# A change to a kernel

A Trainium2 kernel in Tile for eight cores. Each change is traced through the code before it is run; then its result is given, and at the end why.

## The inputs

From the reference program:

~~~python
D_MODEL = 1024
BATCH = 1
SEQ = 512
DEPTH = 2
CTX_LEN = 256
GRID_W = 64
Q_BLOCK = 128
ROPE_THETA = 10000.0
EPS = 1e-6
F_GROUPS = 4
F_GROUP_DIM = 128
F_WIDTH = F_GROUPS * F_GROUP_DIM
MLA_HEADS = 8
MLA_Q_RANK = 256
MLA_KV_RANK = 256
MLA_NOPE_DIM = 64
MLA_ROPE_DIM = 32
MLA_QK_DIM = MLA_NOPE_DIM + MLA_ROPE_DIM
MLA_V_DIM = 64
MLA_WIDTH = MLA_HEADS * MLA_V_DIM
GQA_HEADS = 8
GQA_KV_HEADS = 2
GQA_GROUP = GQA_HEADS // GQA_KV_HEADS
GQA_HEAD_DIM = 64
GQA_WIDTH = GQA_HEADS * GQA_HEAD_DIM
GQA_KV_WIDTH = GQA_KV_HEADS * GQA_HEAD_DIM
N_BRANCHES = 3
D_FF = 4 * D_MODEL
N_MOD = 6
KV_COLS = MLA_KV_RANK + MLA_ROPE_DIM + 2 * GQA_KV_WIDTH
KV_SPLITS = (MLA_KV_RANK, MLA_KV_RANK + MLA_ROPE_DIM, MLA_KV_RANK + MLA_ROPE_DIM + GQA_KV_WIDTH)
REST_SPLITS = (F_WIDTH, F_WIDTH + MLA_Q_RANK, F_WIDTH + MLA_Q_RANK + GQA_WIDTH)
IN_COLS = KV_COLS + F_WIDTH + MLA_Q_RANK + GQA_WIDTH + N_BRANCHES * D_MODEL
kernel_name = "hybrid_fourier_mla_gqa_dit_prefix"
def setup_float32(seed: int = 0) -> dict:
    key = jax.random.key(0)
    ks = iter(jax.random.split(key, 32))
    def nrm(shape, scale):
        return jax.random.normal(next(ks), shape, jnp.float32) * scale
    def gain(shape):
        return 1.0 + nrm(shape, 0.02)
    L, D = DEPTH, D_MODEL
    beta = (8.0 * DEPTH) ** -0.25
    return {
        "x": nrm((BATCH, SEQ, D), 1.0),
        "c": nrm((BATCH, D), 1.0),
        "ctx": nrm((BATCH, CTX_LEN, D), 1.0),
        "c_ctx": nrm((D,), 1.0),
        "w_ada": nrm((L, D, N_MOD * D), 0.5 * D ** -0.5),
        "b_ada": nrm((L, N_MOD * D), 0.01),
        "w_in": nrm((L, D, IN_COLS), D ** -0.5),
        "b_gate": nrm((L, N_BRANCHES * D), 0.01),
        "mla_q_g": gain((L, MLA_Q_RANK)),
        "mla_kv_g": gain((L, MLA_KV_RANK)),
        "w_uq": nrm((L, MLA_Q_RANK, MLA_HEADS * MLA_QK_DIM), MLA_Q_RANK ** -0.5),
        "w_uk": nrm((L, MLA_KV_RANK, MLA_HEADS * MLA_NOPE_DIM), MLA_KV_RANK ** -0.5),
        "w_uv": nrm((L, MLA_KV_RANK, MLA_HEADS * MLA_V_DIM), MLA_KV_RANK ** -0.5),
        "gqa_q_g": gain((L, GQA_HEAD_DIM)),
        "gqa_k_g": gain((L, GQA_HEAD_DIM)),
        "w_fo": nrm((L, F_WIDTH, D), F_WIDTH ** -0.5),
        "w_mo": nrm((L, MLA_WIDTH, D), MLA_WIDTH ** -0.5),
        "w_go": nrm((L, GQA_WIDTH, D), GQA_WIDTH ** -0.5),
        "w_o": nrm((L, D, D), beta * D ** -0.5),
        "ln1_g": gain((L, D)),
        "ln1_b": nrm((L, D), 0.02),
        "w1": nrm((L, D, D_FF), D ** -0.5),
        "w2": nrm((L, D_FF, D), beta * D_FF ** -0.5),
        "ln2_g": gain((L, D)),
        "ln2_b": nrm((L, D), 0.02),
    }
def setup_float32(seed=0):
    import zlib
    import numpy as np
    out = dict(_drawn_inputs(seed))
    spreads = {}
    factors = {'ctx': 8.0,
     'c_ctx': 5.103,
     'b_ada': 6.855,
     'b_gate': 8.0,
     'mla_q_g': 8.0,
     'mla_kv_g': 8.0,
     'w_uq': 8.0,
     'w_uk': 8.0,
     'w_uv': 2.696,
     'gqa_q_g': 8.0,
     'gqa_k_g': 8.0,
     'w_go': 2.734}
    for name, (base, spread) in spreads.items():
        noise = np.random.default_rng([zlib.crc32(name.encode()), seed]).standard_normal(out[name].shape)
        drawn = base * np.exp(spread * noise) if base else spread * noise
        out[name] = __import__('jax').numpy.asarray(drawn.astype(out[name].dtype))
    for name, factor in factors.items():
        out[name] = (out[name] * factor).astype(out[name].dtype)
    return out
def setup_inputs():
    return {k: jnp.asarray(v).astype(jnp.bfloat16) for k, v in setup_float32(0).items()}
~~~

## The kernel

This version passes the check below. Parts that the changes do not touch are left out, as marked.

~~~python
import numpy as np
import concourse.bass as bass
import concourse.tile as tile
from concourse import mybir
F32 = mybir.dt.float32
F16 = mybir.dt.float16
BF = mybir.dt.bfloat16
AF = mybir.ActivationFunctionType
OP = mybir.AluOpType
AX = mybir.AxisListType
CORE = ("core_a", "core_b", "hbm")
GROUPS = [list(range(8))]
NT = 96
EPS = 1e-6
ALPHA = 4.0 ** 0.25
def input_shard_spec():
    return {
        "x": (None, CORE, None),
        "ctx": (None, CORE, None),
        "w1": (None, None, CORE),
        "w2": (None, CORE, None),
        "w_ada": (None, None, CORE),
        "b_ada": (None, CORE),
    }
def _rope_tables():
    rows = np.repeat(np.arange(8), 64).astype(np.float64)
    cols = np.tile(np.arange(64), 8).astype(np.float64)
    def ang(d):
        n = d // 4
        fr = 10000.0 ** (-np.arange(n) / n)
        return np.concatenate([rows[:, None] * fr, cols[:, None] * fr], axis=-1)
# ... lines 32 to 41 left out
def _dft():
    def cs(n):
        i = np.arange(n)
        a = 2 * np.pi * ((i[:, None] * i[None, :]) % n) / n
        return np.cos(a) / np.sqrt(n), -np.sin(a) / np.sqrt(n)
    cd, sd = cs(128)
    dfeat = np.concatenate([cd, -sd], axis=1)
    c5, s5 = cs(512)
    c2, s2 = cs(256)
    fx = np.stack([c5, s5]).reshape(2, 8, 4, 16, 512).transpose(1, 3, 2, 0, 4).reshape(128, 4, 2, 512)
    fc = np.stack([c2, s2]).reshape(2, 8, 2, 16, 256).transpose(1, 3, 2, 0, 4).reshape(128, 2, 2, 256)
    return dfeat.astype(np.float16), fx.astype(np.float16), fc.astype(np.float16)
def kernel(tc, ins, outs):
    nc = tc.nc
    V, S, G, T, Y = nc.vector, nc.scalar, nc.gpsimd, nc.tensor, nc.sync
# ... lines 57 to 64 left out
    pid = Y.partition_id()
    def a2a_many(pairs, pattern="R P S F -> S P R F", kind="rearrange", sizes=None):
        dsts = [p[0] for p in pairs]
        with tc.collective(replica_groups=GROUPS, shared_outs=dsts, sems=1) as cc:
            (recv,) = cc.sems
            inc = 0
            for dst, src, *own in pairs:
                inc += cc.remote_dma_broadcast_einops(dst, src, remote_sem=recv,
                                                      **(own[0] if own else {kind: pattern, "sizes": sizes}))
            cc.wait_inc(recv, inc, acquire=dsts)
    def a2a(dst, src, *a, **k):
        a2a_many([(dst, src)], *a, **k)
    dep = mybir.DependencyInfo(mybir.DependencyClass.Sync, mybir.DependencyReason.DATA)
# ... lines 78 to 80 left out
    def hold(m):
        gate[:] = [m] * window[0]
    def wload(o, i):
        d = Y.dma_start(out=o, in_=i)
        if gate:
            tc.add_manual_dep(d.ins, gate.pop().ins.name, dep, reason="loads stay out of the exchange's way")
        if len(chain) >= window[0]:
            tc.add_manual_dep(d.ins, chain[-window[0]].ins.name, dep, reason="paced weight loads")
        chain.append(d)
    def wload_k(o, i, per=1):
        n = o.shape[1]
        for k in range(0, n, per):
            wload(o[:, k:k + per], i[:, k:k + per])
    def allg(dst, src, pattern="R p f -> S p R f"):
        a2a(dst, src, pattern, "repeat")
    with tc.sbuf_pool(name="const", bufs=1) as cp, \
# ... lines 97 to 99 left out
        def big(shape, dt=BF):
            return bigp.tile(shape, dt, name="bigw", tag="bigw")
        def ps2(shape, dt=F32):
            return pp.tile(shape, dt, name="ps2", tag="ps2", bufs=2)
        def ps1(shape, dt=F32):
            return pp.tile(shape, dt, name="ps1", tag="ps1", bufs=4)
        x = wp.tile([NT, 1024], F32, name="x0", tag="xres", bufs=2)
        xin = wp.tile([NT, 1024], BF, name="xin", tag="phase_small")
        Y.dma_start(out=xin[0:64, :], in_=ins["x"][0, :, :])
        crow = cp.tile([16, 128], BF, name="crow")
        S.dma_start(out=crow[0:8, :], in_=ins["c"][0, :].rearrange("(k p) -> k p", k=8))
        S.dma_start(out=crow[8:16, :], in_=ins["c_ctx"][:].rearrange("(k p) -> k p", k=8))
        S.dma_start(out=xin[64:96, :], in_=ins["ctx"][0, :, :])
        i32 = cp.tile([128, 128], F32, name="i32")
        G.dma_start(out=i32[:], in_=c_i32[:, :])
        brow = cp.tile([12, 128], BF, name="brow")
        bgrow = cp.tile([6, 128], BF, name="bgrow")
        adaw = {}
        def load_ada(l):
            adaw[l] = big([128, 8, 6, 128])
            wload_k(adaw[l][:], ins["w_ada"][l, :, :].rearrange("(k p) (j c) -> p k j c", p=128, j=6), 2)
# ... lines 121 to 126 left out
        i16 = cp.tile([128, 128], F16, name="i16")
        G.dma_start(out=i16[:], in_=c_i16[:, :])
        i16x = cp.tile([128, 128], F16, name="i16x")
        G.tensor_scalar(out=i16x[:], in0=i16[:], scalar1=16.0, scalar2=None, op0=OP.mult)
        ia = cp.tile([NT, NT], F32, name="ia")
        G.tensor_scalar(out=ia[:], in0=i32[0:NT, 0:NT], scalar1=ALPHA, scalar2=None, op0=OP.mult)
        rope = cp.tile([NT, 2, 96], F32, name="rope")
        Y.dma_start(out=rope[:], in_=c_rope[bass.ds(pid, 1), :, :, :].rearrange("o t a b -> (o t) a b"))
        dft_d = cp.tile([128, 256], F16, name="dft_d")
        dft_x = cp.tile([128, 4, 2, 512], F16, name="dft_x")
        dft_c = cp.tile([128, 2, 2, 256], F16, name="dft_c")
        epst = cp.tile([128, 1], F32, name="epst")
        V.memset(epst[:], EPS)
        e16 = cp.tile([16, 128], F32, name="e16")
        th0 = S.activation(out=e16[:], in_=crow[:], func=AF.Tanh, scale=0.5)
        pl = S.preload_act_table_set("natural_log_exp_and_others")
        tc.add_manual_dep(pl.ins, th0.ins.name, dep, reason="table after the tanh")
        region = tc.manual_schedule(engines={mybir.EngineType.DVE})
        region.__enter__()
        V.scalar_tensor_tensor(out=e16[:], in0=e16[:], scalar=1.0, in1=crow[:], op0=OP.add, op1=OP.mult)
        pc = ps1([128, 16])
        T.transpose(pc[:, 0:16], e16[:], i32[0:16, 0:16])
        sc_f = cp.tile([128, 16], F32, name="sc_f")
        sb = cp.tile([128, 18], F32, name="sb")
        V.tensor_scalar(out=sc_f[:, 0:16], in0=pc[:, 0:16], scalar1=0.5, scalar2=None, op0=OP.mult)
        sc_m = cp.tile([128, 2, 8, 2], BF, name="sc_m")
        scv = sc_f[:, 0:16].rearrange("p (q k) -> p k q", q=2)
        V.tensor_copy(out=sc_m[:, 0], in_=scv)
        V.tensor_tensor(out=sc_m[:, 1], in0=scv, in1=sc_m[:, 0], op=OP.subtract)
        V.tensor_copy(out=x[:], in_=xin[:])
        region.__exit__(None, None, None)
        def biases():
            bf_ = cp.tile([12, 128], F32, name="bf_")
            bgf = cp.tile([6, 128], F32, name="bgf")
            G.tensor_copy(out=bf_[:], in_=brow[:])
            G.tensor_copy(out=bgf[:], in_=bgrow[:])
            pb = ps1([128, 18])
            T.transpose(pb[:, 0:12], bf_[:], i32[0:12, 0:12])
            T.transpose(pb[:, 12:18], bgf[:], i32[0:6, 0:6])
            V.tensor_copy(out=sb[:, 0:12], in_=pb[:, 0:12])
            V.tensor_scalar(out=sb[:, 12:18], in0=pb[:, 12:18], scalar1=0.5, scalar2=None, op0=OP.mult)
# ... lines 168 to 170 left out
        def ada_mod(l):
            w = adaw[l]
            own = wp.tile([128, 6, 2], F32, name="ownT", tag="adaownT", bufs=2)
# ... lines 174 to 186 left out
            allm = wp.tile([128, 6, 8, 2], F32, name="modT", tag="modT", bufs=2)
# ... lines 188 to 193 left out
        def ada_gain(l, j):
            gb = wp.tile([128, 8, NT], F32, name="gb", tag="wa")
            for q, (a, b) in enumerate(((0, 64), (64, 96))):
                S.copy(out=gb[:, :, a:b], in_=modT[l, j][:, :, q:q + 1].broadcast_to([128, 8, b - a]))
            gm = wp.tile([NT, 8, 128], F32, name="gmod", tag="gmod%d" % j)
            for half in range(2):
                p = ps1([NT, 4, 128])
                for k in range(4):
                    T.transpose(p[:, k, :], gb[:, half * 4 + k, :], i32[:])
                S.copy(out=gm[:, half * 4:half * 4 + 4, :], in_=p[:])
            gmod[l, j] = gm
        def h8(ap, half):
            return ap[:, half * 4:(half + 1) * 4, :]
        def stats(xt, R):
            st = wp.tile([NT, 2, 6], F32, name="st", tag="st", bufs=2)
            for i in range(2):
                marks["stats"] = V.bn_stats(out=st[R, i, :], in_=xt[i][R, :])
            mv = wp.tile([NT, 2], F32, name="mv", tag="mv", bufs=2)
            V.bn_aggr(out=mv[R], in_=st[R])
            r = wp.tile([NT, 1], F32, name="rstd", tag="rstd", bufs=4)
            S.activation(out=r[R], in_=mv[R, 1:2], func=AF.Ln, bias=epst[R, :])
            S.activation(out=r[R], in_=r[R], func=AF.Exp, scale=-0.5)
            return mv, r
        def modulate(p, k0, o, sc, sh, parts):
            n = p.shape[1]
            for q, (a, b) in enumerate(parts):
                V.tensor_tensor(out=o[:, :, a:b], in0=p[:, :, a:b],
                                in1=sc[:, k0:k0 + n, q:q + 1].broadcast_to([128, n, b - a]), op=OP.mult)
            return [(a, b, sh[:, k0:k0 + n, q:q + 1].broadcast_to([128, n, b - a])) for q, (a, b) in enumerate(parts)]
        ada_mod(0)
        def load_norm(l, n):
            t = []
            for nm in "gb":
                w = wp.tile([NT, 1024], BF, name="ln" + nm, tag="ln" + nm)
                wload(w[:], ins["ln%d_%s" % (n, nm)][l:l + 1, :].broadcast_to([NT, 1024]))
                t.append(w)
            return t
        def layer(l, x):
# ... lines 232 to 250 left out
            wU = wUG[:, 0:3584].rearrange("p (k c) -> p k c", k=2)
            wG = wUG[:, 3584:3584 + 3072].rearrange("p (k b c) -> p k b c", k=8, b=3)
            for c0, nm, n in ((0, "w_uq", 768), (768, "w_uk", 512), (1280, "w_uv", 512)):
                wload(wU[:, :, c0:c0 + n], ins[nm][l, :, :].rearrange("(k p) c -> p k c", p=128))
            if not last:
                wload_k(wB[:, :, 288:800], win[:, :, 544:1056], 2)
            gv = wp.tile([NT, 640], BF, name="gv", tag="gv")
# ... lines 258 to 260 left out
            G.dma_start(out=gv[:, 576:640], in_=ins["gqa_k_g"][l:l + 1, :].broadcast_to([NT, 64]))
            if last:
                hold(marks["stats"])
            for b in range(3):
                wload(wG[:, :, b, :], win[:, :, 1824 + b * 1024:2848 + b * 1024][:, :, bass.ds(pid * 128, 128)])
            window[0] = 2
            if l == 0:
                G.dma_start(out=dft_d[:], in_=c_df[:, :])
            def rows64(nm, r):
                return ins[nm][l, r * 64:(r + 2) * 64, :].rearrange("(r p) c -> p r c", p=64)
            wGF = big([128, 8, 1024])
            def load_gf():
                if l == 0:
                    window[0] = 3
                    hold(marks["mpack"])
                    wload(dft_x[:, 0:2], c_fx[:, 0:2, :, :])
                    wload(dft_x[:, 2:4], c_fx[:, 2:4, :, :])
                    wload(dft_c[:], c_fc[:, :, :, :])
                    hold(marks["th"])
                else:
                    hold(marks["hh"])
                for r in range(0, 8, 2):
                    wload(wGF[0:64, r:r + 2, :], rows64("w_go", r))
                    wload(wGF[64:128, r:r + 2, :], rows64("w_fo", r))
            with tc.sbuf_pool(name="attn%d" % l, bufs=1) as ap:
                h = wp.tile([NT, 1024], F32, name="h", tag="wa")
                mv, r = stats([x[:, 0:512], x[:, 512:1024]], slice(0, NT))
                hh = ap.tile([128, 8, NT], F16, name="hh")
                hl = ap.tile([128, 8, NT], F16, name="hl")
# ... lines 290 to 293 left out
                for half in range(2):
                    p = ps1([128, 4, NT])
                    for j in range(4):
                        k = half * 4 + j
                        T.transpose(p[:, j, :], h[:, k * 128:(k + 1) * 128], i32[0:NT, 0:NT])
                    hm = ap.tile([128, 4, NT], F32, name="hm", tag="t9" if half else "t4")
                    for a, b, sh in modulate(p, half * 4, hm, modT[l, 1], modT[l, 0], [(0, 64), (64, 96)]):
                        V.tensor_tensor(out=hm[:, :, a:b], in0=hm[:, :, a:b], in1=sh, op=OP.add)
                    marks["hh"] = S.copy(out=hh[:, half * 4:half * 4 + 4, :], in_=hm[:])
                    V.tensor_tensor(out=hl[:, half * 4:half * 4 + 4, :], in0=hm[:],
                                    in1=hh[:, half * 4:half * 4 + 4, :], op=OP.subtract)
                ntg = 64 if last else NT
                hA = ap.tile([128, 8, 8, ntg], F16, name="hA")
                def gather_h():
                    allg(hA[:], hh[:, :, 0:ntg], "R p k t -> S p R k t") if last else \
                        allg(hA[:].rearrange("p r k t -> p r (k t)"), hh[:].rearrange("p k t -> p (k t)"))
                gather_h()
                if last:
                    load_gf()
                def proj(p, w, c0, n, two):
                    srcs = (hh, hl) if two else (hh,)
                    tot = 8 * len(srcs)
                    i = 0
                    for s in srcs:
                        for k in range(8):
                            T.matmul(p, s[:, k, :], w[:, k, c0:c0 + n], start=i == 0, stop=i == tot - 1)
                            i += 1
                cn = ap.tile([NT, 512], F32, name="cn", tag="t5")
                sq = ap.tile([NT, 512], F32, name="sq", tag="t2")
                pq = ps1([NT, 256])
                proj(pq[:], wA, 0, 256, True)
                pkv = ps1([NT, 288])
                proj(pkv[:], wB, 0, 288, True)
                ss = ap.tile([NT, 2], F32, name="ss")
                S.activation(out=sq[:, 0:256], in_=pq[:], func=AF.Square, scale=1.0 / 16, accum_out=ss[:, 0:1])
                S.activation(out=sq[:, 256:512], in_=pkv[:, 0:256], func=AF.Square, scale=1.0 / 16,
                             accum_out=ss[:, 1:2])
                rs = ap.tile([NT, 2], F32, name="rs")
                S.activation(out=rs[:], in_=ss[:], func=AF.Ln, bias=epst[0:NT, :])
                S.activation(out=rs[:], in_=rs[:], func=AF.Exp, scale=-0.5)
                nw = ap.tile([NT, 2], F32, name="nw")
                V.tensor_tensor(out=nw[:], in0=rs[:], in1=rs[:], op=OP.mult)
                V.scalar_tensor_tensor(out=nw[:], in0=ss[:], scalar=EPS, in1=nw[:], op0=OP.add, op1=OP.mult)
                V.tensor_scalar(out=nw[:], in0=nw[:], scalar1=-0.5, scalar2=1.5, op0=OP.mult, op1=OP.add)
                V.tensor_tensor(out=rs[:], in0=rs[:], in1=nw[:], op=OP.mult)
                V.tensor_scalar(out=rs[:, 0:1], in0=rs[:, 0:1], scalar1=96.0 ** -0.5, scalar2=None, op0=OP.mult)
                V.scalar_tensor_tensor(out=cn[:, 0:256], in0=pq[:], scalar=rs[:, 0:1], in1=gv[:, 0:256],
                                       op0=OP.mult, op1=OP.mult)
                V.scalar_tensor_tensor(out=cn[:, 256:512], in0=pkv[:, 0:256], scalar=rs[:, 1:2],
                                       in1=gv[:, 256:512], op0=OP.mult, op1=OP.mult)
                kr = ap.tile([NT, 32], F32, name="kr")
                krt = ap.tile([NT, 2, 32], F32, name="krt")
                V.tensor_tensor(out=krt[:], in0=pkv[:, 256:288].unsqueeze(1).broadcast_to([NT, 2, 32]),
                                in1=rope[:, :, 0:32], op=OP.mult)
                V.tensor_tensor(out=kr[:, 0:16], in0=krt[:, 0, 0:16], in1=krt[:, 1, 16:32], op=OP.subtract)
                V.tensor_tensor(out=kr[:, 16:32], in0=krt[:, 1, 0:16], in1=krt[:, 0, 16:32], op=OP.add)
                NG = 3 if hi2 else 2
                GP = 128 if hi2 else 64
                GD = BF if hi2 else F16
                gpack = ap.tile([128, 8, 3, NT], GD, name="gpack", tag="t6")
                gk = ap.tile([128, 8, 2, NT], GD, name="gk")
                gqx = ap.tile([128, 8, 64], GD, name="gqx")
                gqc = ap.tile([128, 8, 32], GD, name="gqc")
                pg = ps1([NT, 8, 64])
                proj(pg[:], wA, 256, 512, hi2)
                pk = ps1([NT, 256])
                if hi2:
                    proj(pk[:, 0:128], wA, 768, 128, True)
# ... lines 362 to 364 left out
                gt = ap.tile([NT, 2, 2, 64], F32, name="gt")
# ... lines 366 to 369 left out
                y = ap.tile([NT, 10, 64], F32, name="gy", tag="t1")
                ya = ap.tile([NT, 10, 64], F32, name="gya", tag="t2")
                yb = ap.tile([NT, 10, 64], F32, name="gyb", tag="t3")
                ss10 = ap.tile([NT, 10], F32, name="ss10")
                S.activation(out=ya[:, 0:8, :], in_=pg[:], func=AF.Square, scale=0.125)
                S.activation(out=ya[:, 8:10, :], in_=pk[:, 0:128].rearrange("p (a b) -> p a b", a=2),
                             func=AF.Square, scale=0.125)
                V.reduce_sum(out=ss10[:], in_=ya[:], axis=AX.X)
                S.activation(out=ss10[:], in_=ss10[:], func=AF.Ln, bias=epst[0:NT, :])
                S.activation(out=ss10[:], in_=ss10[:], func=AF.Exp, scale=-0.5)
                V.tensor_tensor(out=y[:, 0:8, :], in0=pg[:],
                                in1=ss10[:, 0:8].unsqueeze(2).broadcast_to([NT, 8, 64]), op=OP.mult)
# ... lines 382 to 388 left out
                V.tensor_tensor(out=y[:, :, 0:32], in0=ya[:, :, 0:32], in1=yb[:, :, 32:64], op=OP.subtract)
                V.tensor_tensor(out=y[:, :, 32:64], in0=yb[:, :, 0:32], in1=ya[:, :, 32:64], op=OP.add)
                vpack = ap.tile([NT, 8, 196], F16, name="vpack")
                fpack = ap.tile([NT, 8, 128], F16, name="fpack")
                vall = ap.tile([128, 6, 196], F16, name="vall")
                fall = ap.tile([128, 6, 128], F16, name="fall")
                for c0 in (64, 194):
                    V.memset(vpack[:, :, c0:c0 + 2], 1.0)
                for a in range(2):
                    S.copy(out=vpack[:, a * 4:a * 4 + 4, 130:194],
                           in_=pk[:, 128 + 64 * a:192 + 64 * a].unsqueeze(1).broadcast_to([NT, 4, 64]))
                def f_proj():
                    pf = ps2([128, 4, NT])
                    for j in range(4):
                        for k in range(8):
                            T.matmul(pf[:, j, :], wB[:, k, 288 + j * 128:288 + (j + 1) * 128], hh[:, k, :],
                                     start=k == 0, stop=k == 7)
                    ft = ap.tile([128, 4, NT], F16, name="ft")
                    S.copy(out=ft[:], in_=pf[:])
                    return ft
                def f_dft(ft):
                    pab = ps2([NT, 4, 256])
                    for j in range(4):
                        T.matmul(pab[:, j, :], ft[:, j, :], dft_d[:], start=True, stop=True)
                    for ab in range(2):
                        (S.copy if ab else V.tensor_copy)(
                            out=fpack[:, :, 64 * ab:64 * ab + 64].rearrange("p (g h) c -> p g h c", h=2),
                            in_=pab[:, :, ab * 128:(ab + 1) * 128].rearrange("p g (h c) -> p g h c", h=2))
                gsm = ap.tile([128, 8, ntg], F32, name="gsm")
                gso = ap.tile([128, 2, 8, ntg], F16, name="gso", tag="t9")
                gth = [ap.tile([128, 8, ntg], F32 if b == 1 else F16, name="gth%d" % b) for b in range(3)]
                gsend = [gso[:, 0], gsm[:], gso[:, 1]]
                def gate_of(b):
                    for q0, q1 in [(0, 64)] if last else [(0, 64), (64, 96)]:
                        p = ps1([128, 8, q1 - q0])
                        for k in range(8):
                            T.matmul(p[:], wG[:, k, b, :], hA[:, :, k, q0:q1], start=k == 0, stop=k == 7)
                        marks["th"] = S.activation(out=gsend[b][:, :, q0:q1], in_=p[:], func=AF.Tanh, scale=0.5,
                                                   bias=sb[:, 12 + 3 * l + b:13 + 3 * l + b])
                ch = ap.tile([128, 4, NT], F16, name="ch")
                cl = ap.tile([128, 4, NT], F16, name="cl")
                def lat_t():
                    pt = ps1([128, 4, NT])
                    for j in range(4):
                        T.transpose(pt[:, j, :], cn[:, j * 128:(j + 1) * 128], i32[0:NT, 0:NT])
                    S.copy(out=ch[:], in_=pt[:])
                    V.tensor_tensor(out=cl[:], in0=pt[:], in1=ch[:], op=OP.subtract)
                def up(p, c0, n, kk0, parts_, two=True):
                    for i, sp in ((0, ch), (1, cl)):
                        if i in parts_ and (two or i == 0):
                            for k in range(2):
                                T.matmul(p, sp[:, kk0 + k, :], wU[:, k, c0:c0 + n], start=i == 0 and k == 0,
                                         stop=i == int(two) and k == 1)
                def up_v():
                    puv = ps1([NT, 8, 64])
                    up(puv[:], 1280, 512, 2, (0, 1), hi2)
                    S.copy(out=vpack[:, :, 0:64], in_=puv[:])
                    if hi2:
                        V.tensor_tensor(out=vpack[:, :, 66:130], in0=puv[:], in1=vpack[:, :, 0:64], op=OP.subtract)
                    else:
                        V.memset(vpack[:, :, 66:130], 0.0)
                    a2a_many([(vall[:], vpack[:])], "R (t p) S f -> S (R p) t f", sizes={"t": 6})
                qf = ap.tile([NT, 8, 96], F32, name="qf", tag="t4")
                kf = ap.tile([NT, 8, 96], F32, name="kf", tag="t5")
                pu = {}
                def up_qk(parts_):
                    if 0 in parts_:
                        pu["q"] = ps2([NT, 2, 512])
                        pu["k"] = ps1([NT, 8, 64])
                    puq, puk = pu["q"], pu["k"]
                    for a in range(2):
                        up(puq[:, a, 0:384], a * 384, 384, 0, parts_)
                    up(puk[:], 768, 512, 2, parts_)
                    if 1 not in parts_:
                        return
                    ra = ap.tile([NT, 8, 32], F32, name="ra")
                    rb = ap.tile([NT, 8, 32], F32, name="rb")
                    pqv = puq[:, :, 0:384].rearrange("p a (b d) -> p a b d", b=4)
                    for a in range(2):
                        sl = slice(a * 4, a * 4 + 4)
                        S.copy(out=qf[:, sl, 0:64], in_=pqv[:, a, :, 0:64])
                        for dst, cs in ((ra, 0), (rb, 1)):
                            V.tensor_tensor(out=dst[:, sl, :], in0=pqv[:, a, :, 64:96],
                                            in1=rope[:, cs, 0:32].unsqueeze(1).broadcast_to([NT, 4, 32]), op=OP.mult)
                    V.tensor_tensor(out=qf[:, :, 64:80], in0=ra[:, :, 0:16], in1=rb[:, :, 16:32], op=OP.subtract)
                    V.tensor_tensor(out=qf[:, :, 80:96], in0=rb[:, :, 0:16], in1=ra[:, :, 16:32], op=OP.add)
                    S.copy(out=kf[:, :, 0:64], in_=puk[:])
                    S.copy(out=kf[:, :, 64:96], in_=kr[:].unsqueeze(1).broadcast_to([NT, 8, 32]))
                def gqa_t():
                    pkt = ps1([64, 2, NT])
                    for hd in range(2):
                        T.transpose(pkt[:, hd, :], y[:, 8 + hd, :], i32[0:NT, 0:NT])
# ... lines 481 to 499 left out
                    pairs = [(gqx[gr], gpack[gr, :, 0, 0:64]),
                             (gk[gr, :, 0:NG - 1, :].rearrange("p r s t -> p r (s t)"),
                              gpack[gr, :, 1:NG, :].rearrange("p r s t -> p r (s t)"))]
                    if not last:
                        pairs.append((gqc[gr], gpack[gr, :, 0, 64:96]))
                    a2a_many(pairs)
                mpack = ap.tile([NT, 8, 4, NT], BF, name="mpack", tag="t7")
                mk = ap.tile([NT, 8, 2, NT], BF, name="mk")
                mqx = ap.tile([NT, 2, 8, 64], BF, name="mqx")
                mqc = ap.tile([NT, 2, 8, 32], BF, name="mqc")
                def mla_t(src, sl):
                    p = ps2([NT, 2, 512])
                    for hd in range(8):
                        T.transpose(p[:, hd // 4, (hd % 4) * NT:(hd % 4 + 1) * NT], src[:, hd, :], i32[0:NT, 0:NT])
                    for a in range(2):
                        pv = p[:, a, 0:384].rearrange("p (b t) -> p b t", b=4)
                        marks["mpack"] = S.copy(out=mpack[:, a * 4:a * 4 + 4, sl, :], in_=pv)
                        V.tensor_tensor(out=mpack[:, a * 4:a * 4 + 4, sl + 1, :], in0=pv,
                                        in1=mpack[:, a * 4:a * 4 + 4, sl, :], op=OP.subtract)
                def mla_send():
                    pairs = [(mqx[:, i], mpack[:, :, i, 0:64]) for i in range(2)]
                    pairs.append((mk[:].rearrange("p r s t -> p r (s t)"),
                                  mpack[:, :, 2:4, :].rearrange("p r s t -> p r (s t)")))
                    if not last:
                        pairs += [(mqc[:, i], mpack[:, :, i, 64:96]) for i in range(2)]
                    a2a_many(pairs)
                with tc.manual_schedule(engines={mybir.EngineType.PE}):
                    if last:
                        ft = f_proj()
                        lat_t()
                        gate_of(1)
                        up_v()
                        up_qk((0, 1))
                        gqa_t()
                        gate_of(0)
                        mla_t(kf, 2)
                        mla_t(qf, 0)
                        f_dft(ft)
                    else:
# ... lines 539 to 544 left out
                        mla_t(qf, 0)
                        gate_of(1)
                        f_dft(ft)
                        gate_of(0)
                    mla_send()
                def gate_send():
                    pl = S.preload_act_table_set("natural_log_exp_and_others")
                    tc.add_manual_dep(pl.ins, marks["th"].ins.name, dep, reason="table after the tanh")
                    a2a_many([(fall[:], fpack[:], {"rearrange": "R (t p) S f -> S (R p) t f", "sizes": {"t": 6}})] +
                             [(gth[b][:], gsend[b]) for b in (1, 0, 2)])
                if not last:
                    load_gf()
                if last:
                    hold(marks["mpack"])
                wM = big([128, 8, 1024])
                for r in range(0, 8, 2):
                    wload(wM[0:64, r:r + 2, :], rows64("w_mo", r))
                    if hi2:
                        wload(wM[64:128, r:r + 2, :], rows64("w_mo", r))
                nt_ = 64 if last else NT
                nqt = 4 if last else 6
                otok = ap.tile([128, 2, 6, 128], F16, name="otok", tag="t4")
                opk = [ap.tile([128, 8, nt_], F16, name="opk%d" % i, tag=("t6", "t9")[i]) for i in range(2)]
                oall = [ap.tile([128, 8, nt_], F16, name="oall%d" % i, tag=("t3", "t7")[i]) for i in range(2)]
                z = ap.tile([128, 8, NT], F32, name="z", tag="t1")
                zhl = ap.tile([128, 2, 8, NT], F16, name="zhl", tag="t5")
                zh, zl = zhl[:, 0], zhl[:, 1]
                if last:
                    V.memset(otok[:, 1, 0:4, 64:128], 0.0)
                po = {}
                def score(mla, qt):
                    ctxq = qt >= 4
                    qs = slice((qt % 4) * 128, (qt % 4) * 128 + 128)
                    if mla:
                        q4 = (mqc if ctxq else mqx)[:].rearrange("p s r t -> p s (r t)")
                        terms = [(q4[:, a, qs], mk, b, 96) for a, b in ((0, 0), (1, 0), (0, 1))]
                    else:
                        q3 = (gqc if ctxq else gqx)[:].rearrange("p r t -> p (r t)")
                        terms = [(q3[0:GP, qs], gk, b, GP) for b in range(NG - 1)]
                    psc = ps2([128, 8, 128])
                    if ctxq:
                        pv = psc[:, 0:2, :].rearrange("p a b -> p (a b)").rearrange("p (r t) -> p r t", r=8)
                        outs_ = [(pv, slice(0, 8), slice(64, 96))]
                    else:
                        pv = psc[:, :, 0:96]
                        outs_ = [(psc[:, h * 4:h * 4 + 4, 0:96], slice(h * 4, h * 4 + 4), slice(0, 96))
                                 for h in range(2)]
                    for o, rr, tt in outs_:
                        for i, (q, src, sl, rows) in enumerate(terms):
                            T.matmul(o, q, src[0:rows, rr, sl, tt], start=i == 0, stop=i == len(terms) - 1)
                    nt = 2 if ctxq else 6
                    nm = ap.tile([128, 1], F32, name="nm", tag="nm", bufs=4)
                    V.tensor_reduce(out=nm[:], in_=pv, axis=AX.XY, op=OP.max, negate=True)
                    return pv, nm
                def expo(mla, qt, pv, nm):
                    nt = 2 if qt >= 4 else 6
                    pr = ap.tile([128, 768], F16, name="pr", tag="pr", bufs=2)
                    S.activation(out=pr[:, 0:nt * 128].rearrange("p (t r j) -> p r t j", t=nt, r=8),
                                 in_=pv.rearrange("p r (t j) -> p r t j", t=nt), func=AF.Exp, bias=nm[:])
                    return pr
                def flip(mla, qt, pr):
                    nt = 2 if qt >= 4 else 6
                    ppt = ps1([128, 6, 128], F16)
                    for t in range(nt):
                        T.transpose(ppt[:, t, :], pr[:, t * 128:(t + 1) * 128], i16[:])
                    ptr = ap.tile([128, 6, 128], F16, name="ptr", tag="ptr", bufs=2)
                    if not mla and qt % 2 == 1:
                        S.copy(out=ptr[:, 0:nt, :], in_=ppt[:, 0:nt, :])
                    else:
                        V.tensor_copy(out=ptr[:, 0:nt, :], in_=ppt[:, 0:nt, :])
                    return ptr
                def weigh(mla, qt, ptr):
                    ctxq = qt >= 4
                    nt = 2 if ctxq else 6
                    if qt == 0:
                        po[mla] = ps1([128, 6, 65])
                    vo = 4 if ctxq else 0
                    cols = ((0, 65), (66, 64))[:2 if hi2 else 1] if mla else ((130, 65),)
# ... lines 623 to 628 left out
                def normalize(mla, q0, q1):
                    n = q1 - q0
                    p = po[mla]
                    rsum = ap.tile([128, 4], F32, name="rsum", tag="rsum", bufs=2)
                    V.reciprocal(out=rsum[:, 0:n], in_=p[:, q0:q1, 64])
                    rb_ = rsum[:, 0:n].unsqueeze(2).broadcast_to([128, n, 64])
                    blk = otok[:, int(mla), q0:q1, :]
                    if mla and hi2:
                        of = ap.tile([128, 4, 64], F32, name="of", tag="of")
                        V.tensor_tensor(out=of[:, 0:n, :], in0=p[:, q0:q1, 0:64], in1=rb_, op=OP.mult)
                        S.copy(out=blk[:, :, 0:64], in_=of[:, 0:n, :])
                        V.tensor_tensor(out=blk[:, :, 64:128], in0=of[:, 0:n, :], in1=blk[:, :, 0:64], op=OP.subtract)
                    else:
                        V.tensor_tensor(out=blk[:, :, 0:64], in0=p[:, q0:q1, 0:64], in1=rb_, op=OP.mult)
                pfx = {}
                def fourier(i):
                    if i == 0:
                        pfx[0] = ps1([128, 6, 64])
                    w, vo, nt = (dft_x, 0, 4) if i < 4 else (dft_c, 4, 2)
                    c = slice((i % 4) * 128, (i % 4) * 128 + 128)
                    for t in range(nt):
                        for ab in range(2):
                            T.matmul(pfx[0][:, i, :], w[:, t, ab, c], fall[:, vo + t, 64 * ab:64 * ab + 64],
                                     start=t == 0 and ab == 0, stop=t == nt - 1 and ab == 1)
                    if i == nqt - 1:
                        S.copy(out=otok[:, 0, 0:nqt, 64:128], in_=pfx[0][:, 0:nqt, :])
                def send_o(i):
                    p = ps1([128, 6, 128], F16)
                    for q in range(nqt):
                        T.transpose(p[:, q, :], otok[:, i, q, :], i16[:])
                    marks["opk"] = S.copy(out=opk[i][:, :, 0:64], in_=p[:, 0:4, :].rearrange("p q (r t) -> p (q r) t", r=2))
                    if not last:
                        V.tensor_copy(out=opk[i][:, :, 64:96], in_=p[:, 4:6, :].rearrange("p q (r t) -> p (q r) t", r=4))
                    a2a(oall[i][:], opk[i][:])
                pbr = {}
                wO = big([128, 8, 1024])
                def load_o():
                    hold(marks["opk"])
                    wload_k(wO, ins["w_o"][l, :, :].rearrange("(k p) c -> p k c", p=128))
                    return load_norm(l, 1)
                def branches(half, part):
                    if part == 0:
                        pbr[half] = ps1([128, 4, nt_]), ps1([128, 4, nt_])
                    pgq, pff = pbr[half]
                    for j in (0, 1) if part == 0 else (2, 3):
                        c = slice((half * 4 + j) * 128, (half * 4 + j + 1) * 128)
                        for r in range(8):
                            T.matmul(pgq[:, j, :], wGF[0:64, r, c], oall[0][0:64, r, :], start=r == 0, stop=r == 7)
                            T.matmul(pff[:, j, :], wGF[64:128, r, c], oall[0][64:128, r, :], start=r == 0, stop=r == 7)
                    if part == 0:
                        return
                    hs = slice(half * 4, half * 4 + 4)
                    zt = ap.tile([128, 4, NT], F32, name="zt", tag="t2")
                    V.scalar_tensor_tensor(out=z[:, hs, 0:nt_], in0=gth[0][:, hs, 0:nt_], scalar=1.0, in1=pff[:],
                                           op0=OP.add, op1=OP.mult)
                    V.scalar_tensor_tensor(out=zt[:, :, 0:nt_], in0=gth[2][:, hs, 0:nt_], scalar=1.0, in1=pgq[:],
                                           op0=OP.add, op1=OP.mult)
                    V.tensor_tensor(out=z[:, hs, 0:nt_], in0=z[:, hs, 0:nt_], in1=zt[:, :, 0:nt_], op=OP.add)
                ENG = mybir.EngineType
                with tc.manual_schedule(engines={ENG.PE, ENG.DVE, ENG.Activation}):
                    tiles = [(m, q) for m in (False, True) for q in range(nqt)]
                    prs, ptrs = {}, {}
                    N = len(tiles)
                    def after(i):
                        m, q = tiles[i]
                        if q == 3:
                            normalize(m, 0, 4)
                        if q == 5:
                            normalize(m, 4, 6)
                    early = [score(*tiles[0])]
                    gate_of(2)
                    gate_send()
                    for i in range(N + 2):
                        if i < N:
                            sc_ = early.pop(0) if early else score(*tiles[i])
                            prs[i] = expo(*tiles[i], *sc_)
                        if 0 <= i - 2:
                            weigh(*tiles[i - 2], ptrs[i - 2])
                            after(i - 2)
                        if 0 <= i - 1 < N:
                            ptrs[i - 1] = flip(*tiles[i - 1], prs[i - 1])
                        if i >= 2:
                            for q in range(2 * i - 4, min(nqt, 2 * i - 2)):
                                fourier(q)
                        if i == nqt + 1:
                            send_o(0)
                            lgb1 = load_o()
                        if i == N:
                            branches(0, 0)
                    branches(0, 1)
                    send_o(1)
                    branches(1, 0)
                    branches(1, 1)
                    ada_gain(l, 2)
                    mr = slice(0, 128 if hi2 else 64)
                    pms = []
                    for half in range(2):
                        pm = ps2([128, 4, nt_])
                        for j in range(4):
                            c = slice((half * 4 + j) * 128, (half * 4 + j + 1) * 128)
                            for r in range(8):
                                T.matmul(pm[:, j, :], wM[mr, r, c], oall[1][mr, r, :], start=r == 0, stop=r == 7)
                        hs = slice(half * 4, half * 4 + 4)
                        zt = ap.tile([128, 4, NT], F32, name="zt", tag="t2")
                        z_ = V.scalar_tensor_tensor(out=zt[:, :, 0:nt_], in0=gth[1][:, hs, 0:nt_], scalar=1.0,
                                                    in1=pm[:], op0=OP.add, op1=OP.mult)
                        if half == 0:
                            marks["z"] = z_
                        if hi2:
                            V.tensor_tensor(out=z[:, hs, 0:nt_], in0=z[:, hs, 0:nt_], in1=zt[:, :, 0:nt_], op=OP.add)
                            S.copy(out=zh[:, hs, 0:nt_], in_=z[:, hs, 0:nt_])
                            V.tensor_tensor(out=zl[:, hs, 0:nt_], in0=z[:, hs, 0:nt_], in1=zh[:, hs, 0:nt_],
                                            op=OP.subtract)
                        else:
                            V.tensor_tensor(out=zh[:, hs, 0:nt_], in0=z[:, hs, 0:nt_], in1=zt[:, :, 0:nt_], op=OP.add)
                    pmx = [ps2([NT, 512]) for n in range(2)]
                    srcs = (zh, zl) if hi2 else (zh,)
                    for half in range(2):
                        for n in range(2):
                            for i, sz in enumerate(srcs):
                                for k in range(half * 4, half * 4 + 4):
                                    T.matmul(pmx[n][0:nt_, :], sz[:, k, 0:nt_], wO[:, k, n * 512:(n + 1) * 512],
                                             start=i == 0 and k == 0, stop=i == len(srcs) - 1 and k == 7)
            hold(marks["z"])
            if l == 0:
# ... lines 754 to 760 left out
            R = slice(0, 64) if last else slice(0, NT)
            nr = 64 if last else NT
            def post(t, lgb, final=False):
                lg, lb = lgb
                mv, r = stats(t, R)
                if final:
                    xa = [fp.tile([64, 8, 512], BF, name="xa%d" % n) for n in range(2)]
                    with tc.collective(replica_groups=GROUPS, shared_outs=[a[:] for a in xa], sems=2) as cc:
                        sems = list(cc.sems)
                        incs = []
                        for n in range(2):
                            cs = slice(n * 512, (n + 1) * 512)
                            o = fp.tile([64, 512], F32, name="of%d" % n)
                            ob = fp.tile([64, 512], BF, name="ob%d" % n)
                            V.scalar_tensor_tensor(out=o[:], in0=t[n][R, :], scalar=mv[R, 0:1], in1=lg[R, cs],
                                                   op0=OP.subtract, op1=OP.mult)
                            V.scalar_tensor_tensor(out=ob[:], in0=o[:], scalar=r[R], in1=lb[R, cs],
                                                   op0=OP.mult, op1=OP.add)
                            incs.append(cc.remote_dma_broadcast_einops(xa[n][:], ob[:], remote_sem=sems[n],
                                                                       repeat="R p f -> S p R f"))
                        for n in range(2):
                            cc.wait_inc(sems[n], incs[n], acquire=[xa[n][:]])
                    for n, q in ((0, Y), (1, S)):
                        q.dma_start(out=out[0, :, n * 512:(n + 1) * 512].rearrange("(r p) f -> p r f", r=8), in_=xa[n][:])
                    return None
                o = wp.tile([NT, 1024], F32, name="xn", tag="xres", bufs=2)
                for n in range(2):
# ... lines 788 to 795 left out
            t = wp.tile([NT, 1024], F32, name="t", tag="wa")
# ... lines 797 to 804 left out
            with tc.sbuf_pool(name="ffn%d" % l, bufs=1) as fp:
                h2f = fp.tile([NT, 1024], F16, name="h2f")
# ... lines 807 to 817 left out
                for q, (a, b) in enumerate(parts):
                    n = b - a
                    hm = fp.tile([128, 8, n], F32, name="hm2_%d" % q)
                    hT = fp.tile([128, 8, n], F16, name="hT%d" % q)
# ... lines 822 to 825 left out
                    hA[q] = fp.tile([128, 8, 8, n], F16, name="hA%d" % q)
                    hTs[q] = hT
                with tc.collective(replica_groups=GROUPS, shared_outs=[hA[q][:] for q in hA], sems=len(parts)) as cc:
# ... lines 829 to 832 left out
                    for q in hA:
                        cc.wait_inc(sems[q], incs[q], acquire=[hA[q][:]])
                if l == 0:
                    ada_mod(1)
                u = fp.tile([128, 4, 8, nt_], F16, name="u")
                for q, (a, b) in enumerate(parts):
                    n = b - a
                    for m in range(4):
# ... lines 841 to 845 left out
                        rl = fp.tile([128, 8, 64], F16, name="rl", tag="rl", bufs=2)
# ... lines 847 to 851 left out
                def second(m0, m1):
                    part = fp.tile([128, 8, m1 - m0, nt_], F16, name="part%d" % m0)
                    pk_ = fp.tile([128, 8, m1 - m0, nt_], F16, name="rv%d" % m0)
# ... lines 855 to 869 left out
                def total(i):
                    m0, m1 = pieces[i]
                    for m in range(m0, m1):
                        for r_ in range(8):
                            T.matmul(py[m // 4][0:nt_, m % 4 * 128:(m % 4 + 1) * 128], got[i][:, r_, m - m0, :], i16x[:],
                                     start=False, stop=r_ == 7 and m % 4 == 3)
# ... lines 876 to 889 left out
~~~

## The check

Each version is built for the chip and then run in the instruction-level simulator with its race detector on. The run must end, and the outputs must be finite and agree with the reference within bounds. A version can fail by a data race, a semaphore race, a deadlock, NaN or inf, wrong values, a read of memory that it has not written, or a refusal by the build. The simulator fills memory that was never written with NaN and refuses most reads of bytes that still belong to an earlier tile. Tile gives a tile its slot at its first write; tiles of one tag take their slots in the order in which the code first writes them, while other ready work may be reordered; a deadlock over slots is found when the kernel is built.

## Change 1, to the kernel above

~~~diff
--- before.py
+++ after.py
@@ -303,7 +303,7 @@
                     V.tensor_tensor(out=hl[:, half * 4:half * 4 + 4, :], in0=hm[:],
                                     in1=hh[:, half * 4:half * 4 + 4, :], op=OP.subtract)
                 ntg = 64 if last else NT
-                hA = ap.tile([128, 8, 8, ntg], F16, name="hA")
+                hA = ap.tile([128, 8, 8, ntg], F16, name="hA", tag="hA")
                 def gather_h():
                     allg(hA[:], hh[:, :, 0:ntg], "R p k t -> S p R k t") if last else \
                         allg(hA[:].rearrange("p r k t -> p r (k t)"), hh[:].rearrange("p k t -> p (k t)"))
@@ -414,15 +414,19 @@
                         (S.copy if ab else V.tensor_copy)(
                             out=fpack[:, :, 64 * ab:64 * ab + 64].rearrange("p (g h) c -> p g h c", h=2),
                             in_=pab[:, :, ab * 128:(ab + 1) * 128].rearrange("p g (h c) -> p g h c", h=2))
-                gsm = ap.tile([128, 8, ntg], F32, name="gsm")
-                gso = ap.tile([128, 2, 8, ntg], F16, name="gso", tag="t9")
+                gsm = ap.tile([128, 8, ntg], F32, name="gsm", tag="gsm")
+                gso = ap.tile([128, 8, ntg], F16, name="gso", tag="t9")
                 gth = [ap.tile([128, 8, ntg], F32 if b == 1 else F16, name="gth%d" % b) for b in range(3)]
-                gsend = [gso[:, 0], gsm[:], gso[:, 1]]
+                gsend = [gso[:], gsm[:], None]
+                late = ap.tile([128, 8, ntg], F32, name="late")
+                def gate_mm(b, q0, q1):
+                    p = ps1([128, 8, q1 - q0])
+                    for k in range(8):
+                        T.matmul(p[:], wG[:, k, b, :], hA[:, :, k, q0:q1], start=k == 0, stop=k == 7)
+                    return p
                 def gate_of(b):
                     for q0, q1 in [(0, 64)] if last else [(0, 64), (64, 96)]:
-                        p = ps1([128, 8, q1 - q0])
-                        for k in range(8):
-                            T.matmul(p[:], wG[:, k, b, :], hA[:, :, k, q0:q1], start=k == 0, stop=k == 7)
+                        p = gate_mm(b, q0, q1)
                         marks["th"] = S.activation(out=gsend[b][:, :, q0:q1], in_=p[:], func=AF.Tanh, scale=0.5,
                                                    bias=sb[:, 12 + 3 * l + b:13 + 3 * l + b])
                 ch = ap.tile([128, 4, NT], F16, name="ch")
@@ -551,7 +555,11 @@
                     pl = S.preload_act_table_set("natural_log_exp_and_others")
                     tc.add_manual_dep(pl.ins, marks["th"].ins.name, dep, reason="table after the tanh")
                     a2a_many([(fall[:], fpack[:], {"rearrange": "R (t p) S f -> S (R p) t f", "sizes": {"t": 6}})] +
-                             [(gth[b][:], gsend[b]) for b in (1, 0, 2)])
+                             [(gth[b][:], gsend[b]) for b in (1, 0)])
+                def gate_late():
+                    gsl = ap.tile([128, 8, ntg], F16, name="gsl", tag="gsm")
+                    gsend[2] = gsl[:]
+                    S.activation(out=gsend[2], in_=late[:], func=AF.Tanh, scale=0.5, bias=sb[:, 14 + 3 * l:15 + 3 * l])
                 if not last:
                     load_gf()
                 if last:
@@ -659,8 +667,11 @@
                     marks["opk"] = S.copy(out=opk[i][:, :, 0:64], in_=p[:, 0:4, :].rearrange("p q (r t) -> p (q r) t", r=2))
                     if not last:
                         V.tensor_copy(out=opk[i][:, :, 64:96], in_=p[:, 4:6, :].rearrange("p q (r t) -> p (q r) t", r=4))
-                    a2a(oall[i][:], opk[i][:])
+                    a2a_many([(oall[i][:], opk[i][:])] + ([(gth[2][:], gsend[2])] if i else []))
+                    if i:
+                        S.preload_act_table_set("natural_log_exp_and_others")
                 pbr = {}
+                yg = ap.tile([128, 8, NT], F32, name="yg", tag="hA")
                 wO = big([128, 8, 1024])
                 def load_o():
                     hold(marks["opk"])
@@ -678,12 +689,9 @@
                     if part == 0:
                         return
                     hs = slice(half * 4, half * 4 + 4)
-                    zt = ap.tile([128, 4, NT], F32, name="zt", tag="t2")
                     V.scalar_tensor_tensor(out=z[:, hs, 0:nt_], in0=gth[0][:, hs, 0:nt_], scalar=1.0, in1=pff[:],
                                            op0=OP.add, op1=OP.mult)
-                    V.scalar_tensor_tensor(out=zt[:, :, 0:nt_], in0=gth[2][:, hs, 0:nt_], scalar=1.0, in1=pgq[:],
-                                           op0=OP.add, op1=OP.mult)
-                    V.tensor_tensor(out=z[:, hs, 0:nt_], in0=z[:, hs, 0:nt_], in1=zt[:, :, 0:nt_], op=OP.add)
+                    S.copy(out=yg[:, hs, 0:nt_], in_=pgq[:])
                 ENG = mybir.EngineType
                 with tc.manual_schedule(engines={ENG.PE, ENG.DVE, ENG.Activation}):
                     tiles = [(m, q) for m in (False, True) for q in range(nqt)]
@@ -695,9 +703,9 @@
                             normalize(m, 0, 4)
                         if q == 5:
                             normalize(m, 4, 6)
-                    early = [score(*tiles[0])]
-                    gate_of(2)
                     gate_send()
+                    early = [score(*tiles[0]), score(*tiles[1])]
+                    lx = gate_mm(2, 0, 64)
                     for i in range(N + 2):
                         if i < N:
                             sc_ = early.pop(0) if early else score(*tiles[i])
@@ -713,7 +721,13 @@
                         if i == nqt + 1:
                             send_o(0)
                             lgb1 = load_o()
+                        if i == 0:
+                            S.copy(out=late[:, :, 0:64], in_=lx[:])
+                        if i == 1 and not last:
+                            lc = gate_mm(2, 64, 96)
+                            S.copy(out=late[:, :, 64:96], in_=lc[:])
                         if i == N:
+                            gate_late()
                             branches(0, 0)
                     branches(0, 1)
                     send_o(1)
@@ -730,6 +744,9 @@
                                 T.matmul(pm[:, j, :], wM[mr, r, c], oall[1][mr, r, :], start=r == 0, stop=r == 7)
                         hs = slice(half * 4, half * 4 + 4)
                         zt = ap.tile([128, 4, NT], F32, name="zt", tag="t2")
+                        V.scalar_tensor_tensor(out=yg[:, hs, 0:nt_], in0=gth[2][:, hs, 0:nt_], scalar=1.0,
+                                               in1=yg[:, hs, 0:nt_], op0=OP.add, op1=OP.mult)
+                        V.tensor_tensor(out=z[:, hs, 0:nt_], in0=z[:, hs, 0:nt_], in1=yg[:, hs, 0:nt_], op=OP.add)
                         z_ = V.scalar_tensor_tensor(out=zt[:, :, 0:nt_], in0=gth[1][:, hs, 0:nt_], scalar=1.0,
                                                     in1=pm[:], op0=OP.add, op1=OP.mult)
                         if half == 0:
~~~

### Trace

1. Hunks in order.
 - `hA` gets the explicit tag `"hA"` (pool `ap`, bufs 1).
 - `gsm` gets the tag `"gsm"`; `gso` in `t9` loses its pair dimension; `gsend[2]` becomes `None`; a new F32 tile `late` appears; `gate_mm` is split out of `gate_of` (one `ps1` bank each).
 - `gate_send` sends `fall` and gates 1 and 0 only; `gate_late` creates `gsl` (F16, tag `gsm`) and applies the tanh to `late`.
 - `send_o(1)` also carries `gth[2]`, then preloads the table set; `yg` (F32) is a second tile of tag `hA`.
 - `branches` loses `zt` and its two DVE instructions; ACT copies `pgq` into `yg`.
 - The attention loop opens with `gate_send`, two scores and `lx`; copies to `late` come at `i == 0` and `i == 1`; `gate_late` comes at `i == N`.
 - The `pm` loop gains two DVE instructions on `yg` and `z`.

2. Shapes and space. `gso` was 2·8·96·2 = 3072 bytes a partition and is now 1536. The other tiles of `t9`, `hm` (4·96·4 = 1536) and `opk[1]` (8·96·2 = 1536), do not exceed that. `late` adds 8·96·4 = 3072. `gsl` (1536) fits the 3072-byte `gsm` slot, and `yg` (3072) fits the 12288-byte `hA` slot. Net growth is about 1536 bytes with ntg = 96. The total cannot be formed from the printed lines and the growth is small.

3. Is `late` written everywhere before `in_=late[:]`? In the last layer ntg is 64, and `S.copy(out=late[:, :, 0:64], in_=lx[:])` at i = 0 fills it. In the other layer `lc` fills 64:96 at i = 1. `gate_late` runs at i = N, which is 8 or 12. All three are on ACT inside the manual region, in that order. No unwritten byte is read.

4. Is the gate itself unchanged? The matmul keeps `wG[:, k, b, :]` with b = 2 and `start=k == 0, stop=k == 7`. The bias column was 12 + 3l + 2 and is now `14 + 3 * l`, the same. The scale 0.5 is applied to the F32 sums as before. The output is F16, as `gth[2]` is. `lx` is [128,8,64] F32 = 2048 bytes, exactly one bank, and `lc` takes 1024.

5. Does `gsend[2]` still hold `None` when it is sent? `gate_send` names `(1, 0)` only. `send_o(0)` runs at i = nqt + 1 (5 or 7) with `i` = 0 as its argument, so the added pair is absent. `send_o(1)` follows the loop, after `gate_late` has set `gsend[2] = gsl[:]`. Pattern and shapes, [128,8,ntg] on both sides, are those the gates used in the earlier exchange.

6. Can `gsl` overwrite `gsm` while it is being sent? The two share one slot. `gsm` is read by `(gth[b][:], gsend[b])` for b = 1, issued before the loop, and Tile's release of `gsm` depends on all its accessors, that send included. `gsl` gets the slot at its first write, the tanh at i = N. For a cycle the earlier send would have to need something after that tanh; its sources are `fpack`, `gsm` and `gso`, all made before the region. Order and progress both hold.

7. `yg` over `hA`. The last readers of `hA` are `lx` and, in the first layer, `lc` at i = 1. `yg` is first written by `S.copy(out=yg[:, hs, 0:nt_], in_=pgq[:])` in `branches(0, 1)`, after the loop. Could a peer still be writing `hA`? `cc.wait_inc(recv, inc, acquire=dsts)` waits for every arrival before the matmuls that read the tile, and the release of `hA` follows those matmuls. The slot is quiet by then.

8. PSUM slots for the opening. `ps2` tiles take two banks, two slots; `ps1` has four. PE order is score 0, score 1, `lx`. The two scores hold both `ps2` slots.
 - i = 0: `early.pop(0)` gives tile 0, ACT does expo 0, then the `lx` copy frees that bank.
 - i = 1: tile 1 is popped, expo 1 runs, then flip 0 with a `ppt`, then `lc`, which has its own bank.
 - i = 2: score 2 needs the slot of tile 0, whose readers (reduce 0, expo 0) are earlier on DVE and ACT. Then `po[False]`, `ppt` for tile 1 and `pfx` make three `ps1` tiles.
 The second score waits for an older `ps2` holder such as `pab`; its copies sit before the region and need no score. No circular wait appears. `pr` has two buffers: expo 2 needs flip 0, done in PE order at i = 1. `nm` has four, and only two are outstanding.

9. PSUM at the end. At i = N the live `ps1` tiles are `po[True]`, the last `ppt` and two for `branches(0, 0)`: four. `ppt` is freed by a flip copy traced before `branches(0, 0)`. In `branches(0, 1)` `pff` is released by DVE and `pgq` by ACT. Does the ACT copy come late enough to block `send_o(1)`? It precedes that function's `S.copy` in ACT order and waits only for PE matmuls already issued and the free `hA` slot. `po[True]` is released by the last normalize, which precedes it too. `branches(1, 0)` then finds two free banks.

10. Activation tables. `gate_send` still ties the preload to `marks["th"]`, now the last tanh of `gate_of(0)`, set before the region in both printed paths as far as shown. The tanh of `gate_late` comes after every `expo`, since those need i < N; only copies follow until the new preload, which is on ACT in manual order. The Trainium skill's page "ScalarE: Activation LUTs" says a missing function gives wrong results silently, yet a compiler pass places a load before each activation that needs one. A different load position costs time only.

11. Arithmetic of `z`. Formerly z = (g0+1)·pff + (g2+1)·pgq, then plus (g1+1)·pm. Now `branches` writes the first term, and the `pm` loop does yg = (g2+1)·yg and z = z + yg before either the `hi2` or the other branch adds `zt`. `yg` covers both halves because `branches(0, 1)` and `branches(1, 1)` ran. In the last layer nt_ = 64, and all reads stop at `0:nt_`. The in-place DVE operations have identical element patterns; `gth[2]` and `yg` start at partition 0, so the two-SBUF-input rule in "VectorE: DVE Perf Modes" about differing quadrants is not met.

12. Arrival of `gth[2]`. It is in the exchange with `oall[1]`: one `recv`, `inc` summed over both pairs, `acquire=dsts` holding both. The DVE read of `gth[2]` follows that acquire through Tile's tracking. `gate_send` sums one pair fewer by the same loop, so no hard-coded count goes stale. `gth[0]` is still sent before its use in `branches`.

13. Removed `zt` in `branches`: tag `t2` keeps the `zt` of the `pm` loop, first written after `gya`; no wait depended on the removed tile. `opk[1]` in `t9` follows `gso`, whose send is in `gate_send`, well before `send_o(1)`. PSUM reads by ACT (`pgq`) and DVE (`pff`) hit different banks, since each is its own `ps1` tile.

14. Left-out lines in `weigh`, `gqa_t` and the first-layer schedule are not judged. No printed line yields a fault. The riskiest new access is the `yg` write over `hA`; it closes on `branches(0, 1)` lying after both `gate_mm(2, …)` calls. Next is `gsl` over `gsm`, closed by the slot release after the send. The forecast is a pass, with some doubt over total space.

Verdict before the run: it passes the check (chance of passing: 86 in 100).

### Result

The version passed the check.

## Why change 1 passed

A near version deadlocked:

~~~text
concourse.bass_interp.DeadlockException: Deadlock detected!
Tile opk1_713 (needed by I-1198, InstTensorCopy from kernel.py::665) is waiting for a slot of tag 't9' of pool 'attn0' (bufs=1); all of that tag's slots are held by gso_485.
If the tiles on a line above must be live at the same time, raise bufs= for their tag or give some of them another tag.
Core 0, ins I-1199, InstTensorCopy from kernel.py::667 deadlocked waiting for instruction I-1198, InstTensorCopy from kernel.py::665 to complete in instruction I-1199
[cut]
~~~

From that version to this one:

~~~diff
--- before.py
+++ after.py
@@ -415,8 +415,8 @@
                             out=fpack[:, :, 64 * ab:64 * ab + 64].rearrange("p (g h) c -> p g h c", h=2),
                             in_=pab[:, :, ab * 128:(ab + 1) * 128].rearrange("p g (h c) -> p g h c", h=2))
-                gsm = ap.tile([128, 8, ntg], F32, name="gsm")
-                gso = ap.tile([128, 2, 8, ntg], F16, name="gso", tag="t9")
+                gsm = ap.tile([128, 8, ntg], F32, name="gsm", tag="gsm")
+                gso = ap.tile([128, 8, ntg], F16, name="gso", tag="t9")
                 gth = [ap.tile([128, 8, ntg], F32 if b == 1 else F16, name="gth%d" % b) for b in range(3)]
-                gsend = [gso[:, 0], gsm[:], gso[:, 1]]
+                gsend = [gso[:], gsm[:], None]
                 late = ap.tile([128, 8, ntg], F32, name="late")
                 def gate_mm(b, q0, q1):
@@ -558,4 +558,6 @@
                              [(gth[b][:], gsend[b]) for b in (1, 0)])
                 def gate_late():
+                    gsl = ap.tile([128, 8, ntg], F16, name="gsl", tag="gsm")
+                    gsend[2] = gsl[:]
                     S.activation(out=gsend[2], in_=late[:], func=AF.Tanh, scale=0.5, bias=sb[:, 14 + 3 * l:15 + 3 * l])
                 if not last:
~~~

The easiest place to break was tag `t9`, with one slot in pool `ap`. `opk[1]` is first written by `marks["opk"] = S.copy(out=opk[i][:, :, 0:64], ...)` in `send_o(1)`, and needs the slot that `gso` holds. Here `gso` is one gate wide. Its last reader is the exchange in `gate_send`, `for b in (1, 0)`, which comes before the loop. The late gate lives in `gsl`, tag `gsm`, whose slot is freed by that same exchange.

In the near version `gsend[2]` was `gso[:, 1]`. Its only send is the second pair of `a2a_many([(oall[i][:], opk[i][:])] + ([(gth[2][:], gsend[2])] if i else []))`, after the copies into `opk[1]`. So `opk[1]` waited for `gso`, and `gso` waited for a send behind those copies. The message names `opk1_713`, tag `t9`, pool `attn0` and holder `gso_485`. It does not name the reader that keeps `gso` alive; the code gives that one. The deciding rule, from the message and the slot rule under "The check": a tile gets its slot at its first write, so in a single-slot tag an older tile must have all its readers able to finish without that write.

In the kernel before the change `gso[:, 1]` was sent in `gate_send`, which protected it.

On a chip. No chip run of this version is shown, and a pass in the simulator leaves that open.

The trace in hindsight. Step 13 decided it: "`opk[1]` in `t9` follows `gso`, whose send is in `gate_send`". That is the relation the near version broke. Step 6 closes the other half, `gsl` over `gsm`. Recounted: `gso` 1536 bytes, `late` 3072, net growth 1536, `lx` 2048, `lc` 1024, and N = 8 or 12 all hold. No conclusion of the trace is false here, but step 7 words one mechanism loosely: `cc.wait_inc` in this form holds nothing itself and only announces the count, and it is the later `gate_mm` reads of the acquired `hA` that wait for it; the release of `hA` still follows those matmuls, so the step's conclusion stands. Step 14 ranked `yg` over `hA` as the riskiest access, though the near run shows that `t9` was the tighter place. The pass settles the doubt over total space and the PSUM slot order of steps 8 and 9, for the build and the simulator. Step 10 also leans on a first-layer schedule partly left out.

To carry over. When a send is moved later into the same exchange as another tile, check that its source does not share a single-slot tag with a tile that must be written before that exchange. If it does, the later tile's first write waits for the send behind it.
